# Buffer opening, slot ownership and issue order in the kernel's own list scheduler

A Trainium2 kernel in Tile, reviewed for correctness before it was run.

## The reference

~~~python
import math
import jax, jax.numpy as jnp
from jax import lax
import numpy as np
D_MODEL = 1024
BATCH = 1
SEQ = 512
DEPTH = 1
CHUNK = 64
RET_HEADS = 8
RET_QK_DIM = 64
RET_V_DIM = 128
DSA_HEADS = 8
DSA_HEAD_DIM = 64
DSA_KV_LATENT = 128
IDX_HEADS = 8
IDX_DIM = 64
IDX_TOPK = 256
Q_BLOCK = 128
N_BUCKETS = 32
MAX_DISTANCE = 128
N_GROUPS = 4
EXPERTS_PER_GROUP = 4
N_EXPERTS = N_GROUPS * EXPERTS_PER_GROUP
EXPERT_FF = 256
EXPERT_TOPK = 2
MOE_BLOCK = 4096
ROPE_BASE = 10000.0
NORM_EPS = 1e-6
GN_EPS = 1e-5
IN_SPLITS = (RET_HEADS * RET_QK_DIM, RET_HEADS * RET_QK_DIM, RET_HEADS * RET_V_DIM, RET_HEADS * RET_V_DIM,
             DSA_HEADS * DSA_HEAD_DIM, DSA_KV_LATENT, IDX_HEADS * IDX_DIM, IDX_DIM, IDX_HEADS)
D_IN = sum(IN_SPLITS)
kernel_name = "chunk_causal_retention_dsa_hmoe_block"
def _split_cols(z, sizes):
    offs, acc = [], 0
    for s in sizes[:-1]:
        acc += s
        offs.append(acc)
    return jnp.split(z, offs, axis=-1)
def rmsnorm(x, g):
    xf = x.astype(jnp.float32)
    y = xf * lax.rsqrt(jnp.mean(xf * xf, axis=-1, keepdims=True) + NORM_EPS)
    return (y * g.astype(jnp.float32)).astype(x.dtype)
def modulate(xn, shift, scale):
    return xn * (1.0 + scale[:, None, :]) + shift[:, None, :]
def rope(x, pos):
    d = x.shape[-1]
    freqs = ROPE_BASE ** (-jnp.arange(0, d, 2, dtype=jnp.float32) / d)
    ang = pos.astype(jnp.float32)[:, None] * freqs[None, :]
    cos = jnp.cos(ang)[None, :, None, :]
    sin = jnp.sin(ang)[None, :, None, :]
    x1, x2 = jnp.split(x.astype(jnp.float32), 2, axis=-1)
    return jnp.concatenate([x1 * cos - x2 * sin, x2 * cos + x1 * sin], axis=-1).astype(x.dtype)
def rel_bucket(rel):
    nb = N_BUCKETS // 2
    ret = (rel > 0).astype(jnp.int32) * nb
    n = jnp.abs(rel)
    max_exact = nb // 2
    nf = jnp.maximum(n, 1).astype(jnp.float32)
    large = max_exact + (jnp.log(nf / max_exact) / math.log(MAX_DISTANCE / max_exact)
                         * (nb - max_exact)).astype(jnp.int32)
    large = jnp.minimum(large, nb - 1)
    return ret + jnp.where(n < max_exact, n, large)
def retention_branch(q, k, v, g, gn_gain):
    B, S, H, dk = q.shape
    dv = v.shape[-1]
    N = S // CHUNK
    dt = q.dtype
    log_gamma = jnp.log(1.0 - 2.0 ** (-5.0 - jnp.arange(H, dtype=jnp.float32)))
    idx = jnp.arange(CHUNK, dtype=jnp.float32)
    intra_decay = jnp.exp(log_gamma[:, None, None] * jnp.abs(idx[:, None] - idx[None, :])).astype(dt)
    k_decay = jnp.exp(log_gamma[:, None] * (CHUNK - 1 - idx)[None, :]).astype(dt)
    q_decay = jnp.exp(log_gamma[:, None] * (idx + 1)[None, :]).astype(dt)
    chunk_decay = jnp.exp(log_gamma * CHUNK)
    qc = q.reshape(B, N, CHUNK, H, dk)
    kc = k.reshape(B, N, CHUNK, H, dk)
    vc = v.reshape(B, N, CHUNK, H, dv)
    scores = jnp.einsum('bnihd,bnjhd->bhnij', qc, kc) * intra_decay[None, :, None]
    o_intra = jnp.einsum('bhnij,bnjhe->bnihe', scores, vc)
    kv = jnp.einsum('bnjhd,hj,bnjhe->nbhde', kc, k_decay, vc)
    cd = chunk_decay.astype(kv.dtype)[None, :, None, None]
    def step(state, kv_n):
        return state * cd + kv_n, state
    _, prev = lax.scan(step, jnp.zeros((B, H, dk, dv), kv.dtype), kv)
    o_inter = jnp.einsum('bnihd,hi,nbhde->bnihe', qc, q_decay, prev)
    o = (o_intra + o_inter).reshape(B, S, H, dv).astype(jnp.float32)
    mu = jnp.mean(o, axis=-1, keepdims=True)
    var = jnp.mean(jnp.square(o - mu), axis=-1, keepdims=True)
    o = ((o - mu) * lax.rsqrt(var + GN_EPS)).reshape(B, S, H * dv) * gn_gain.astype(jnp.float32)
    return (jax.nn.silu(g.astype(jnp.float32)) * o).astype(dt)
def dsa_branch(q, k, v, qi, kidx, wi, rel_bias):
    B, S, H, dh = q.shape
    topk = min(IDX_TOPK, S // 4)
    nblk = S // Q_BLOCK
    key_chunk = jnp.arange(S, dtype=jnp.int32) // CHUNK
    idx_scale = (IDX_DIM ** -0.5) * (IDX_HEADS ** -0.5)
    kidx_f = kidx.astype(jnp.float32)
    def to_blocks(a):
        return a.reshape((B, nblk, Q_BLOCK) + a.shape[2:]).swapaxes(0, 1)
    def one_block(args):
        qb, qib, wb, start = args
        qpos = start + jnp.arange(Q_BLOCK, dtype=jnp.int32)
        qchunk = qpos // CHUNK
        s = jnp.einsum('bqhd,bkd->bqhk', qib.astype(jnp.float32), kidx_f)
        score = jnp.einsum('bqhk,bqh->bqk', jax.nn.relu(s), wb.astype(jnp.float32)) * idx_scale
        admissible = key_chunk[None, :] <= qchunk[:, None]
        score = jnp.where(admissible[None], score, -jnp.inf)
        _, sel = lax.top_k(score, topk)
        valid = key_chunk[sel] <= qchunk[None, :, None]
        kg = jax.vmap(lambda a, i: a[i])(k, sel)
        vg = jax.vmap(lambda a, i: a[i])(v, sel)
        logits = jnp.einsum('bqhd,bqkd->bqhk', qb, kg).astype(jnp.float32) * (dh ** -0.5)
        bias = rel_bias[rel_bucket(sel - qpos[None, :, None])].astype(jnp.float32)
        logits = logits + jnp.transpose(bias, (0, 1, 3, 2))
        logits = jnp.where(valid[:, :, None, :], logits, -jnp.inf)
        p = jax.nn.softmax(logits, axis=-1).astype(vg.dtype)
        return jnp.einsum('bqhk,bqkd->bqhd', p, vg)
    starts = jnp.arange(nblk, dtype=jnp.int32) * Q_BLOCK
    out = lax.map(one_block, (to_blocks(q), to_blocks(qi), to_blocks(wi), starts))
    return out.swapaxes(0, 1).reshape(B, S, H * dh)
def hier_moe(u, w_gr, b_gr, w_er, b_er, w1, w3, w2):
    B, S, D = u.shape
    T = B * S
    t = u.reshape(T, D)
    gl = (t @ w_gr + b_gr).astype(jnp.float32)
    pg = jax.nn.softmax(gl, axis=-1)
    gsel = jnp.argmax(gl, axis=-1)
    gp = jnp.take_along_axis(pg, gsel[:, None], axis=1)[:, 0]
    el = (t @ w_er + b_er).astype(jnp.float32).reshape(T, N_GROUPS, EXPERTS_PER_GROUP)
    el_sel = jnp.take_along_axis(el, gsel[:, None, None], axis=1)[:, 0]
    vals, ids = lax.top_k(el_sel, EXPERT_TOPK)
    wts = jax.nn.softmax(vals, axis=-1) * gp[:, None]
    eid = gsel[:, None].astype(jnp.int32) * EXPERTS_PER_GROUP + ids
    gates = jnp.einsum('tke,tk->te', jax.nn.one_hot(eid, N_EXPERTS, dtype=jnp.float32), wts).astype(u.dtype)
    blk = math.gcd(T, MOE_BLOCK)
    nb = T // blk
    def expert_block(args):
        xb, gb = args
        a = jnp.einsum('td,edf->tef', xb, w1)
        b = jnp.einsum('td,edf->tef', xb, w3)
        hid = jax.nn.silu(a) * b * gb[:, :, None]
        return jnp.einsum('tef,efd->td', hid, w2)
    y = lax.map(expert_block, (t.reshape(nb, blk, D), gates.reshape(nb, blk, N_EXPERTS)))
    return y.reshape(B, S, D)
def setup_inputs(seed: int = 0) -> dict:
    key = jax.random.key(seed)
    ks = jax.random.split(key, 24)
    f = jnp.float32
    L, D = DEPTH, D_MODEL
    RV = RET_HEADS * RET_V_DIM
    DV = DSA_HEADS * DSA_HEAD_DIM
    def nrm(k, shape, scale):
        return jax.random.normal(k, shape, f) * scale
    def gain(k, shape):
        return 1.0 + 0.05 * jax.random.normal(k, shape, f)
    return {
        "x": nrm(ks[0], (BATCH, SEQ, D), 1.0),
        "c": nrm(ks[1], (BATCH, D), 1.0),
        "w_ada": nrm(ks[2], (L, D, 6 * D), 0.5 * D ** -0.5),
        "b_ada": nrm(ks[3], (L, 6 * D), 0.01),
        "norm_mix_g": gain(ks[4], (L, D)),
        "w_in": nrm(ks[5], (L, D, D_IN), D ** -0.5),
        "ret_gn_g": gain(ks[6], (L, RV)),
        "dsa_kv_norm_g": gain(ks[7], (L, DSA_KV_LATENT)),
        "w_dsa_kv_up": nrm(ks[8], (L, DSA_KV_LATENT, 2 * DSA_HEAD_DIM), DSA_KV_LATENT ** -0.5),
        "rel_bias": nrm(ks[9], (N_BUCKETS, DSA_HEADS), 0.5),
        "w_ret_out": nrm(ks[10], (L, RV, D), RV ** -0.5),
        "w_dsa_out": nrm(ks[11], (L, DV, D), DV ** -0.5),
        "w_gate": nrm(ks[12], (L, D, 2 * D), D ** -0.5),
        "b_gate": nrm(ks[13], (L, 2 * D), 0.01),
        "w_o": nrm(ks[14], (L, D, D), D ** -0.5),
        "norm_ffn_g": gain(ks[15], (L, D)),
        "w_group_router": nrm(ks[16], (L, D, N_GROUPS), D ** -0.5),
        "b_group_router": nrm(ks[17], (L, N_GROUPS), 0.01),
        "w_expert_router": nrm(ks[18], (L, D, N_EXPERTS), D ** -0.5),
        "b_expert_router": nrm(ks[19], (L, N_EXPERTS), 0.01),
        "w_exp_gate": nrm(ks[20], (L, N_EXPERTS, D, EXPERT_FF), D ** -0.5),
        "w_exp_up": nrm(ks[21], (L, N_EXPERTS, D, EXPERT_FF), D ** -0.5),
        "w_exp_down": nrm(ks[22], (L, N_EXPERTS, EXPERT_FF, D), EXPERT_FF ** -0.5),
        "norm_final_g": gain(ks[23], (D,)),
    }
def reference(x, c, w_ada, b_ada, norm_mix_g, w_in, ret_gn_g, dsa_kv_norm_g, w_dsa_kv_up, rel_bias,
              w_ret_out, w_dsa_out, w_gate, b_gate, w_o, norm_ffn_g, w_group_router, b_group_router,
              w_expert_router, b_expert_router, w_exp_gate, w_exp_up, w_exp_down, norm_final_g):
    B, S, D = x.shape
    pos = jnp.arange(S, dtype=jnp.int32)
    h = x
    for l in range(DEPTH):
        mod = jax.nn.silu(c) @ w_ada[l] + b_ada[l]
        sh1, sc1, g1, sh2, sc2, g2 = jnp.split(mod, 6, axis=-1)
        u = modulate(rmsnorm(h, norm_mix_g[l]), sh1, sc1)
        z = u @ w_in[l]
        rq, rk, rv, rg, dq, dkv, iq, ik, iw = _split_cols(z, IN_SPLITS)
        rq = rope(rq.reshape(B, S, RET_HEADS, RET_QK_DIM), pos)
        rk = rope(rk.reshape(B, S, RET_HEADS, RET_QK_DIM), pos) * (RET_QK_DIM ** -0.5)
        y_ret = retention_branch(rq, rk, rv.reshape(B, S, RET_HEADS, RET_V_DIM), rg, ret_gn_g[l]) @ w_ret_out[l]
        lat = rmsnorm(dkv, dsa_kv_norm_g[l]) @ w_dsa_kv_up[l]
        dk, dv = jnp.split(lat, 2, axis=-1)
        y_dsa = dsa_branch(dq.reshape(B, S, DSA_HEADS, DSA_HEAD_DIM), dk, dv,
                           iq.reshape(B, S, IDX_HEADS, IDX_DIM), ik, iw, rel_bias) @ w_dsa_out[l]
        ga, gb = jnp.split(jax.nn.sigmoid(u @ w_gate[l] + b_gate[l]), 2, axis=-1)
        h = h + g1[:, None, :] * ((ga * y_ret + gb * y_dsa) @ w_o[l])
        u2 = modulate(rmsnorm(h, norm_ffn_g[l]), sh2, sc2)
        h = h + g2[:, None, :] * hier_moe(u2, w_group_router[l], b_group_router[l], w_expert_router[l],
                                         b_expert_router[l], w_exp_gate[l], w_exp_up[l], w_exp_down[l])
    return rmsnorm(h, norm_final_g)
_drawn_inputs = setup_inputs
def setup_inputs(seed=0):
    import zlib
    import numpy as np
    out = dict(_drawn_inputs(seed))
    spreads = {}
    factors = {'b_ada': 4.94,
     'norm_mix_g': 3.725,
     'ret_gn_g': 8.0,
     'dsa_kv_norm_g': 8.0,
     'rel_bias': 4.734,
     'b_gate': 8.0,
     'norm_ffn_g': 3.402,
     'b_group_router': 8.0,
     'b_expert_router': 35.953}
    for name, (base, spread) in spreads.items():
        noise = np.random.default_rng([zlib.crc32(name.encode()), seed]).standard_normal(out[name].shape)
        drawn = base * np.exp(spread * noise) if base else spread * noise
        out[name] = __import__('jax').numpy.asarray(drawn.astype(out[name].dtype))
    for name, factor in factors.items():
        out[name] = (out[name] * factor).astype(out[name].dtype)
    return out
~~~

## The kernel before

This version produced NaN or inf:

~~~text
NonfiniteError: the PE array's copy of I-628's weights has 266 nan elements, 1.62353515625%
~~~

Parts that the change does not touch are left out, as marked.

~~~python
import math
from contextlib import ExitStack
import numpy as np
import concourse.bass as bass
import concourse.tile as tile
from concourse import mybir
F32 = mybir.dt.float32
F16 = mybir.dt.float16
I32 = mybir.dt.int32
AF = mybir.ActivationFunctionType
OP = mybir.AluOpType
AX = mybir.AxisListType
PSUM = bass.MemoryType.PSUM
DRAM = bass.MemoryType.DRAM
S = 512
D = 1024
KT = D // 128
NT = S // 128
H = 8
E = 16
FF = 256
CHUNK = 64
TOPK = 128
WS = 64.0
IWS = 1.0 / WS
C_RQ, C_RK, C_RV, C_RG, C_DQ, C_DKV, C_IQ, C_IK, C_IW, C_END = (
    0, 512, 1024, 2048, 3072, 3584, 3712, 4224, 4288, 4296)
IDX_SCALE = (64 ** -0.5) * (8 ** -0.5)
BIG = 1.0e30
INADM = -2.0e38
TAKEN = -3.3e38
ROUNDS = 4
SLOTS = ROUNDS * E * 128
K_ID, K_TRI, K_CM, K_COS, K_SIN, K_OH, K_END = (0, 128, 256, 384, 896, 1408, 2048)
def shape_constants():
    k = np.zeros((128, K_END), np.float32)
    p = np.arange(128)
    k[:, K_ID:K_ID + 128] = np.eye(128)
    k[:, K_TRI:K_TRI + 128] = p[:, None] < p[None, :]
    k[:, K_CM:K_CM + 128] = np.where((p[:, None] < 64) & (p[None, :] >= 64), -BIG, 0.0)
    freqs = (10000.0 ** (-np.arange(0, 64, 2, dtype=np.float32) / np.float32(64))).astype(np.float32)
    ang = np.arange(S, dtype=np.float32)[None, :] * freqs[:, None]
    cos, sin = np.cos(ang), np.sin(ang)
    k[:, K_COS:K_COS + S] = np.concatenate([cos, cos, cos, cos])
    k[:, K_SIN:K_SIN + S] = np.concatenate([-sin, sin, -sin, sin])
    rel = np.arange(640) - 511
    n = np.abs(rel)
    nf = np.maximum(n, 1).astype(np.float32)
    large = 8 + (np.log(nf / np.float32(8)) / np.float32(math.log(16.0)) * np.float32(8)).astype(np.int32)
    bucket = np.where(rel > 0, 16, 0) + np.where(n < 8, n, np.minimum(large, 15))
    k[bucket, K_OH + np.arange(640)] = 1.0
    return k
def decay_constants():
    h = np.arange(H, dtype=np.float32)
    lg = np.log(1.0 - 2.0 ** (-5.0 - h)).astype(np.float32)
    j, i = np.arange(128)[:, None], np.arange(S)[None, :]
    same = (i // CHUNK) == (j // CHUNK)
    d = np.where(same, np.abs(i - j), i - j).astype(np.float32)
    m = np.exp(lg[:, None, None] * d[None]).astype(np.float32)
    return np.where((same | (d > 0))[None], m, np.float32(0)).astype(np.float32)
def consts():
    return {"kconst": shape_constants(), "kdecay": decay_constants()}
class Buf:
    def __init__(self, tag, queue, spare):
        self.tag, self.queue, self.spare, self.slot, self.left, self.free_at, self.hist = tag, queue, spare, None, 0, 0.0, []
        self.opened = False
class Slot:
    def __init__(self, tag, off, phase):
        self.tag, self.off, self.phase, self.live, self.over = tag, off, phase, None, []
class Tag:
    def __init__(self, space, size, places):
        self.space, self.size, self.undone, self.closed, self.queues, self.turn = space, size, 0, 0.0, {}, 0
        self.slots = [Slot(self, off, phase) for off, n, phase in places for off in range(off, off + n * size, size)]
class View:
    def __init__(self, buf, make, ap):
        self.buf, self.make, self.ap = buf, make, ap
    def _then(self, f):
        return View(self.buf, lambda base: f(self.make(base)), f(self.ap))
    def __getitem__(self, k):
        return self._then(lambda a: a[k])
    def rearrange(self, *a, **k):
        return self._then(lambda x: x.rearrange(*a, **k))
    def to_broadcast(self, s):
        return self._then(lambda x: x.to_broadcast(s))
    def bitcast(self, d):
        return self._then(lambda x: x.bitcast(d))
class Off:
    def __init__(self, ap):
        self.ap = ap
class Op:
    __slots__ = ("eng", "call", "args", "kw", "prio", "deps", "users", "ndep", "ready", "dur", "dma", "fin", "start",
                 "bufs", "table", "allocs", "acc", "done")
class Engine:
    def __init__(self, prog, name, real):
        self.prog, self.name, self.real = prog, name, real
    def __getattr__(self, method):
        f = getattr(self.real, method)
        return lambda *a, **k: self.prog.record(self, method, f, a, k)
TABLE = {AF.Exp: "exp", AF.Tanh: "exp", AF.Silu: "silu", AF.Sigmoid: "sigmoid"}
def shape_of(ap):
    n = 1
    for c in ap.shape[1:]:
        n *= c
    return n
class Program:
    LAT = {("PE", "DVE"): 200, ("PE", "ACT"): 200, ("DVE", "PE"): 205, ("ACT", "PE"): 230, ("DVE", "ACT"): 130,
           ("ACT", "DVE"): 145, ("DVE", "POOL"): 155, ("POOL", "DVE"): 70, ("DVE", "DVE"): 65, ("ACT", "ACT"): 65,
           ("POOL", "POOL"): 65, ("PE", "PE"): 0}
    def __init__(self, tc, sb, ps):
        self.tc, self.sb, self.ps = tc, sb, ps
        self.sbv = {F32: sb, F16: sb.bitcast(F16), I32: sb.bitcast(I32)}
        self.ops, self.tags, self.dram_hist, self.shift = [], [], {}, 0
        self.immediate = False
        self.clock = {}
        self.table = None
    def tag(self, space, size, *places):
        t = Tag(space, size, places)
        for o in self.tags:
            if o.space != space:
                continue
            for x in o.slots:
                for y in t.slots:
                    if x.off < y.off + size and y.off < x.off + o.size:
                        assert x.phase != y.phase, "slots overlap"
                        (y if x.phase < y.phase else x).over.append(x.tag if x.phase < y.phase else y.tag)
        self.tags.append(t)
        return t
    def base(self, tag, slot, n, dt):
        off = slot.off
        if tag.space == "PS":
            b = off // 2048
            v = self.ps[:, b:b + tag.size // 2048].rearrange("p a b -> p (a b)")
            return v if dt == F32 else v.bitcast(dt)
        e = 2 if dt == F16 else 4
        return self.sbv[dt][:, off // e:off // e + n]
    def tile(self, tag, shape, dt=F32, queue="", spare=0):
        n = 1
        for c in shape:
            n *= c
        assert n * (2 if dt == F16 else 4) <= tag.size, (n, tag.size)
        b = Buf(tag, tag.queues.setdefault(queue, [0, []]), spare)
        if not self.immediate:
            b.queue[1].append(b)
        else:
            b.slot = tag.slots[tag.turn % len(tag.slots)]
            tag.turn += 1
        def make(slot):
            v = self.base(tag, slot, n, dt)
            if tag.space == "PS":
                v = v[:, :n]
            if len(shape) == 2:
                v = v.rearrange("p (a b) -> p a b", b=shape[1])
            elif len(shape) == 3:
                v = v.rearrange("p (a b c) -> p a b c", b=shape[1], c=shape[2])
            return v
        return View(b, make, make(tag.slots[0]))
    def real(self, a):
        if isinstance(a, View):
            return a.make(a.buf.slot)
        if isinstance(a, Off):
            return bass.IndirectOffsetOnAxis(ap=self.real(a.ap), axis=0)
        return a
    @staticmethod
    def box(ap):
        e = mybir.dt.size(ap.dtype)
        d = [list(x) for x in ap.ap]
        return ap.offset, d, e
    def region(self, v):
        if isinstance(v, View):
            off, d, e = self.box(v.ap)
            ps = (self.sb if v.buf.tag.space == "SB" else self.ps).ap[0][0] * 4 // e
            p0, f0 = off // ps, off % ps
            f1 = f0 + sum((c - 1) * abs(s) for s, c in d[1:]) + 1
            if v.buf.tag.space == "PS":
                return v.buf.hist, (0, 128, f0 * e // 2048 * 2048, -(-f1 * e // 2048) * 2048), (p0, p0 + d[0][1], f0 * e, f1 * e)
            return v.buf.hist, (p0, p0 + d[0][1], f0 * e, f1 * e), None
        off, d, e = self.box(v)
        f1 = off + sum((c - 1) * abs(s) for s, c in d) + 1
        return self.dram_hist.setdefault(v.tensor.name, []), (0, 1, off * e, f1 * e), None
    def record(self, eng, method, f, a, k):
        if self.immediate:
            return f(*[self.real(x) for x in a], **{n: self.real(x) for n, x in k.items()})
        op = Op()
        op.eng, op.call, op.args, op.kw, op.done = eng.name, f, a, k, False
        op.prio, op.deps, op.users, op.bufs, op.allocs, op.table = len(self.ops) + self.shift, {}, [], [], [], None
        flat = [("in", x) for x in a] + [(n, x) for n, x in k.items()]
        if "out" not in k:
            flat[0] = ("out", flat[0][1])
        reads, writes = [], []
        for n, x in flat:
            if isinstance(x, Off):
                reads.append(x.ap)
            elif isinstance(x, View) or hasattr(x, "tensor"):
                (writes if n in ("out", "accum_out") else reads).append(x)
        op.acc = method == "matmul" and not k.get("start", True)
        for w, lst in ((False, reads), (True, writes)):
            for v in lst:
                hist, b, exact = self.region(v)
                keep = []
                for o, ob, ow, oe in hist:
                    hit = ob[0] < b[1] and b[0] < ob[1] and ob[2] < b[3] and b[2] < ob[3]
                    if hit and (w or ow) and o is not op and not o.done:
                        if o.eng == "PE" and op.eng == "PE" and w and ow:
                            op.deps[o] = min(op.deps.get(o, 0), 0)
                        else:
                            op.deps[o] = 1
                    if w and hit and b[0] <= ob[0] and ob[1] <= b[1] and b[2] <= ob[2] and ob[3] <= b[3] and exact is None:
                        continue
                    keep.append((o, ob, ow, oe))
                keep.append((op, b, w, exact))
                hist[:] = keep
                if isinstance(v, View) and v.buf not in op.bufs:
                    op.bufs.append(v.buf)
                    if not v.buf.opened:
                        op.allocs.append(v.buf)
                        v.buf.opened = True
                    if v.buf.left == 0:
                        v.buf.tag.undone += 1
                    v.buf.left += 1
        op.ndep = len(op.deps)
        for o in op.deps:
            o.users.append(op)
        self.cost(op, method, a, k, reads, writes)
        self.ops.append(op)
        return op
    def cost(self, op, method, a, k, reads, writes):
        ap = lambda v: v.ap if isinstance(v, View) else v
        ps = lambda v: isinstance(v, View) and v.buf.tag.space == "PS"
        op.dma = 0.0
        out = ap(writes[0])
        n = shape_of(out)
        if "dma" in method:
            tot = cnt = 0
            for v in (writes[0], [r for r in reads][0]):
                x = ap(v)
                e = mybir.dt.size(x.dtype)
                tot_v = 1
                for c in x.shape:
                    tot_v *= c
                tot = tot_v if not tot else min(tot, tot_v)
                run = x.shape[-1] if list(x.ap)[-1][0] == 1 else 1
                cnt = max(cnt, tot_v / run)
            tot *= mybir.dt.size(out.dtype)
            op.dma = max(tot, cnt * 157) / 360.0
            op.dur = 1040.0 if "indirect" in method else 550.0
            return
        if op.eng == "PE":
            f32 = ap(reads[0]).dtype == F32
            if method == "transpose":
                op.dur = 109.0 if f32 else 56.0
            else:
                op.dur = max(27.0, n / 2.4 * (4 if f32 else 1) + 2.5)
                if f32 and n < 128:
                    op.dur = 110.0
            return
        big = max([n] + [shape_of(ap(r)) for r in reads if r is not None])
        scal = sum(1 for r in reads[1:] if shape_of(ap(r)) == 1 and n > 1)
        if op.eng == "ACT":
            op.dur = (52.0 if ps(reads[0]) else 93.0) + big / 1.2 + (93 if scal else 0) + (93 if "accum_out" in k else 0)
            func = a[2] if len(a) > 2 else k["func"]
            op.table = TABLE.get(func)
        elif op.eng == "DVE":
            two = sum(1 for r in reads if shape_of(ap(r)) > 1) > 1
            fast = not two and not any(ps(v) for v in reads) and method in ("tensor_scalar", "tensor_copy", "memset")
            op.dur = 69.0 + big * (0.52 if fast else 1.042) + 61 * min(1, scal)
        else:
            if k.get("op") == OP.pow:
                op.dur = 300 + 165.0 * n
            elif method in ("memset", "iota", "tensor_scalar"):
                op.dur = 60 + 0.87 * n
            else:
                op.dur = 150 + 2.1 * n
    def can_alloc(self, op):
        t, got = 0.0, []
        for b in op.allocs:
            if b.queue[1][b.queue[0]] is not b:
                return None
            best, n = None, 0
            for s in b.tag.slots:
                if s in got or (s.live is not None and s.live.left) or any(o.undone for o in s.over):
                    continue
                n += 1
                f = max([0.0 if s.live is None else s.live.free_at] + [o.closed for o in s.over])
                if best is None or f < best[0]:
                    best = (f, s)
            if best is None or n <= b.spare:
                return None
            t = max(t, best[0])
            got.append(best[1])
        return t, got
    def run(self, slack=0.0):
        ops, self.ops = self.ops, []
        t0 = max(self.clock.values(), default=0.0)
        free = {e: t0 for e in ("PE", "ACT", "DVE", "POOL", "SP")}
        hw = dq = t0
        cand = {e: [] for e in free}
        for o in ops:
            o.ready = t0
            if not o.ndep:
                cand[o.eng].append(o)
        order = []
        left = len(ops)
        while left:
            best = None
            for e, lst in cand.items():
                fe = free[e]
                eb = None
                opts = []
                for o in lst:
                    if o.allocs:
                        r = self.can_alloc(o)
                        if r is None:
                            continue
                        s = max(fe, o.ready, r[0] + 100)
                        opts.append((s, o, r[1]))
                    else:
                        opts.append((max(fe, o.ready), o, None))
                if not opts:
                    continue
                s0 = min(x[0] for x in opts)
                if best is None or s0 < best[0]:
                    pick = min((x for x in opts if x[0] <= s0 + slack),
                               key=lambda x: (x[1].prio + (40 if x[1].table and x[1].table != self.table else 0)))
                    best = (s0, pick)
            assert best, "no instruction can be issued: %d left" % left
            s, o, got = best[1]
            cand[o.eng].remove(o)
            if got:
                for b, i in zip(o.allocs, got):
                    b.slot = i
                    i.live = b
                    b.queue[0] += 1
            d = o.dur
            if o.table and o.table != self.table:
                d += 1283
                self.table = o.table
            o.start = s
            if o.dma:
                if o.eng == "POOL":
                    free["POOL"] = s + d
                    ts = s + d + 700
                else:
                    hw = max(hw, s) + d
                    free[o.eng] = hw if o.eng == "SP" else s + 60
                    ts = hw + 600
                dq = max(dq, ts) + o.dma
                o.fin = dq + 900
            else:
                free[o.eng] = o.fin = s + d
            order.append(o)
            left -= 1
            for u in o.users:
                if o.dma:
                    lat = 0
                elif u.deps[o] == 0:
                    lat = 0
                else:
                    lat = self.LAT.get((o.eng, u.eng), 150)
                u.ready = max(u.ready, o.fin + lat)
                u.ndep -= 1
                if not u.ndep:
                    cand[u.eng].append(u)
            for b in o.bufs:
                b.left -= 1
                b.free_at = max(b.free_at, o.fin)
                if not b.left:
                    b.tag.undone -= 1
                    b.tag.closed = max(b.tag.closed, b.free_at)
        self.clock = dict(free)
        for o in order:
            o.done = True
            o.call(*[self.real(x) for x in o.args], **{n: self.real(x) for n, x in o.kw.items()})
        self.last = order
        return max(o.fin for o in order)
KB = 1024
ARENA = 207 * KB
def block(ctx, tc, A, out):
    nc = tc.nc
    ctx.enter_context(tc.manual_schedule())
    sb = ctx.enter_context(tc.tile_pool(name="sb", bufs=1))
    dram = ctx.enter_context(tc.tile_pool(name="scratch", bufs=1, space=DRAM))
    pp = ctx.enter_context(tc.tile_pool(name="psum", bufs=1, space=PSUM))
    arena = sb.tile([128, ARENA // 4], F32, name="arena")
    banks = pp.tile([128, 8, 512], F32, name="banks")
    R = Program(tc, arena, banks)
    T = R.tile
    PE, ACT, DVE, POOL, SP = (Engine(R, n, e) for n, e in (
        ("PE", nc.tensor), ("ACT", nc.scalar), ("DVE", nc.vector), ("POOL", nc.gpsimd), ("SP", nc.sync)))
    def stt(o, a, s, b, op0, op1, **k):
        return DVE.scalar_tensor_tensor(o, a, s, b, op0=op0, op1=op1, **k)
    def mm3(ps, ah, al, bh, bl, first, last):
        PE.matmul(ps, ah, bh, start=first, stop=False)
        PE.matmul(ps, ah, bl, start=False, stop=False)
        PE.matmul(ps, al, bh, start=False, stop=last)
    bias_row = dram.tile([8, 640], F32, name="bias_row")
    bias_rep = dram.tile([128, 8 * 640], F32, name="bias_rep")
    vec_row = dram.tile([4, D], F32, name="vec_row")
    u2row = dram.tile([S, 2 * D], F16, name="u2row")
    slot_src = dram.tile([E * 128, 1], I32, name="slot_src")
    more_src = dram.tile([SLOTS, 1], I32, name="more_src")
    y2row = dram.tile([2 * S, D], F32, name="y2row")
    x_t = A["x"].rearrange("b (t p) d -> (b t) p d", p=128)
    w_in = A["w_in"].rearrange("l (k p) n -> p (l k) n", p=128)
    w_ada = A["w_ada"].rearrange("l (p t) n -> p (l t) n", p=128)
    wg = A["w_gate"].rearrange("l (k p) n -> p (l k) n", p=128)
    wro = A["w_ret_out"].rearrange("l (k p) n -> p (l k) n", p=128)
    wdo = A["w_dsa_out"].rearrange("l (k p) n -> p (l k) n", p=128)
    wo = A["w_o"].rearrange("l (k p) n -> p (l k) n", p=128)
    Y, U, TMP = 64 * KB, 80 * KB, 128 * KB
    place = {0: 0, 4: TMP + 77 * KB}
    def fixed(shape, dt=F32, phase=0, n=1):
        size = (2 if dt == F16 else 4) * int(np.prod(shape))
        size += -size % 32
        t = R.tag("SB", size, (place[phase], n, phase))
        place[phase] += n * size
        return T(t, shape, dt) if n == 1 else t
    tW8 = R.tag("SB", 8 * KB, (8 * KB, 7, 0), (TMP, 5, 3), (TMP + 56 * KB, 1, 4), (Y, 2, 5))
    tY = R.tag("SB", 8 * KB, (Y, 2, 0))
    tU = R.tag("SB", 8 * KB, (U, 4, 0))
    tOT = R.tag("SB", 4 * KB, (U + 32 * KB, 2, 0))
    tK = R.tag("SB", 1 * KB, (U + 40 * KB, 3, 0))
    tAM = [None] + [R.tag("SB", 512 * (b + 1), (U + 43 * KB + (0, 0, 1024, 2560)[b], 1, 0)) for b in range(1, NT)]
    tXT = R.tag("SB", 4 * KB, (TMP, 4, 0))
    tXN = R.tag("SB", 16 * KB, (TMP + 16 * KB, 1, 0))
    tADA = R.tag("SB", 8 * KB, (TMP + 32 * KB, 3, 0))
    tSQ = R.tag("SB", 4 * KB, (TMP + 56 * KB, 2, 0))
    tACC = R.tag("SB", 1 * KB, (TMP + 64 * KB, 2, 0))
    tU32 = R.tag("SB", 2 * KB, (TMP + 66 * KB, 2, 0))
    tROW = R.tag("SB", 512, (TMP + 70 * KB, 1, 0))
    tOH = R.tag("SB", 2560, (TMP + 71 * KB, 1, 0))
    tBR = R.tag("SB", 2560, (TMP + 74 * KB, 1, 0))
    tCS = R.tag("SB", 4 * KB, (TMP, 1, 1))
    tF2 = R.tag("SB", 2 * KB, (TMP + 4 * KB, 10, 1))
    tH1 = R.tag("SB", 1 * KB, (TMP + 24 * KB, 8, 1))
    tQK = R.tag("SB", 6 * KB, (TMP + 32 * KB, 2, 1))
    tV = R.tag("SB", 4 * KB, (TMP + 44 * KB, 2, 1))
    tSM = R.tag("SB", 5 * KB, (TMP + 52 * KB, 2, 1))
    tM = R.tag("SB", 2 * KB, (TMP + 62 * KB, 2, 1))
    tSG = R.tag("SB", 2 * KB, (TMP + 66 * KB, 3, 1))
    tIK = R.tag("SB", 1 * KB, (TMP + 72 * KB, 2, 1))
    tSC = [None] + [R.tag("SB", 512 * (b + 1), (TMP + 74 * KB + (0, 0, 1024, 2560)[b], 1, 1)) for b in range(1, NT)]
    tDQ = R.tag("SB", 2 * KB, (TMP, 2, 2))
    tDH = R.tag("SB", 2 * KB, (TMP + 4 * KB, 2, 2))
    tBT = R.tag("SB", 4 * KB, (TMP + 8 * KB, 2, 2))
    tBM = R.tag("SB", 4 * KB, (TMP + 16 * KB, 2, 2))
    tLG = R.tag("SB", 4 * KB, (TMP + 24 * KB, 2, 2))
    tPT = R.tag("SB", 4 * KB, (TMP + 32 * KB, 2, 2))
    tGT = R.tag("SB", 2 * KB, (TMP + 40 * KB, 6, 2))
    tMA = R.tag("SB", 2 * KB, (TMP + 52 * KB, 2, 2))
    tMR = R.tag("SB", 8 * KB, (TMP + 56 * KB, 2, 2))
    tHH = R.tag("SB", 16 * KB, (U, 1, 4))
    tVEC = R.tag("SB", 4 * KB, (U + 16 * KB, 4, 4))
    tT4 = R.tag("SB", 4 * KB, (U + 32 * KB, 4, 4))
    tT4H = R.tag("SB", 4 * KB, (TMP + 40 * KB, 3, 4))
    tSA = R.tag("SB", 2 * KB, (TMP + 52 * KB, 2, 4))
    tXG = R.tag("SB", 4 * KB, (TMP + 64 * KB, 2, 4))
    tHT = R.tag("SB", 1 * KB, (TMP + 72 * KB, 2, 4))
    tSW = R.tag("SB", 768, (TMP + 74 * KB, 4, 4))
    tP0 = R.tag("PS", 2 * KB, (0, 6, 0))
    tP1 = R.tag("PS", 2 * KB, (12 * KB, 2, 0))
    tA = R.tag("PS", 2 * KB, (0, 2, 1))
    tF = R.tag("PS", 2 * KB, (4 * KB, 2, 1))
    tB = R.tag("PS", 2 * KB, (8 * KB, 4, 1))
    tL = R.tag("PS", 4 * KB, (8 * KB, 1, 2))
    tPTP = R.tag("PS", 2 * KB, (12 * KB, 2, 2))
    tB4 = R.tag("PS", 2 * KB, (8 * KB, 4, 4))
    def psa():
        return T(tA, [512])
    def psf():
        return T(tF, [512])
    def psb():
        return T(tB, [512])
    tST, tSX = fixed([40], n=3), fixed([8], n=4)
    ident = fixed([128])
    tri = fixed([128])
    cm = fixed([128])
    ones = fixed([128])
    col = fixed([81])
    sm0 = fixed([40])
    mhalf, silc, c8, Bc, ss, rs = (sm0[:, a:b] for a, b in ((0, 1), (1, 9), (9, 17), (17, 25), (25, 29), (29, 33)))
    DVE.memset(ones, 1.0)
    POOL.memset(mhalf, -0.5)
    def rstd(o, v, n, scale, eps):
        DVE.tensor_scalar(o, v, scale, eps, op0=OP.mult, op1=OP.add)
        POOL.tensor_tensor(o, o, mhalf.to_broadcast([128, n]), op=OP.pow)
    uh, ul, rth, rtl = (T(tU, [KT, S], F16) for _ in range(4))
    oth, otl = (T(tOT, [4, S], F16) for _ in range(2))
    def raw_tile():
        return T(tW8, [2048], F32, "raw", 1)
    def split(raw, n=2048):
        hl = T(tW8, [2, 2048], F16, "hl")
        wh, wl = hl[:, 0], hl[:, 1]
        for a in range(0, n, 1024):
            b = min(n, a + 1024)
            ACT.activation(wh[:, a:b], raw[:, a:b], AF.Copy, scale=WS)
            stt(wl[:, a:b], raw[:, a:b], WS, wh[:, a:b], OP.mult, OP.subtract)
        return wh, wl
    def chunk(parts):
        raw = raw_tile()
        n = 0
        for src in parts:
            m = src.shape[1] * src.shape[2]
            SP.dma_start(raw[:, n:n + m].rearrange("p (k n) -> p k n", n=src.shape[2]), src)
            n += m
        return split(raw, n)
    kx = A["kconst"]
    SP.dma_start(ident, kx[:, K_ID:K_ID + 128])
    xs = []
    xnT = T(tXN, [KT, S])
    for t in range(NT):
        xt = T(tXT, [D])
        SP.dma_start(xt, x_t[t])
        xs.append(xt)
    ACT.dma_start(c8, A["c"].rearrange("b (p t) -> p (b t)", p=128))
    rows = T(tROW, [128])
    for o, nm in ((0, "norm_mix_g"), (8, "b_ada"), (56, "b_gate"), (72, "ret_gn_g"), (80, "dsa_kv_norm_g")):
        v = A[nm].rearrange("l (r c) -> (l r) c", c=128)
        ACT.dma_start(rows[o:o + v.shape[0]], v)
    ada, wr = [], []
    for j in range(KT):
        ra = T(tADA, [8, 2, 128])
        for s in range(2):
            SP.dma_start(ra[:, :, s], w_ada[:, :, s * D + j * 128:s * D + (j + 1) * 128])
        rw = raw_tile()
        SP.dma_start(rw[:, :712], w_in[:, j, C_DKV:C_END])
        ada.append(ra)
        wr.append(rw)
    ohb = T(tOH, [640])
    SP.dma_start(ohb, kx[:, K_OH:K_END])
    SP.dma_start(tri, kx[:, K_TRI:K_TRI + 128])
    SP.dma_start(cm, kx[:, K_CM:K_CM + 128])
    ACT.activation(silc, c8, AF.Silu)
    pc = T(tP1, [512])
    PE.transpose(pc[:, :81], rows[:81], ident[:81, :81])
# ... lines 535 to 548 left out
    for j in range(KT):
# ... lines 550 to 554 left out
        pm = T(tP1, [512])
        PE.matmul(pm[:, 0:1], acc[:, 0:128], ones[:, 0:1], start=True, stop=True)
        PE.matmul(pm[:, 1:2], acc[:, 128:256], ones[:, 0:1], start=True, stop=True)
        ab = fixed([2])
        DVE.tensor_scalar(ab[:, 0:1], pm[:, 1:2], Bc[:, j:j + 1], col[:, j:j + 1], op0=OP.add, op1=OP.mult)
# ... lines 560 to 572 left out
    for a, b in ((0, 512), (512, 640)):
        p = T(tP1, [512])
        PE.matmul(p[:8, :b - a], rb[:32], ohb[:32, a:b], start=True, stop=True)
        ACT.activation(brow[:8, a:b], p[:8, :b - a], AF.Copy)
    SP.dma_start(bias_row, brow[:8])
# ... lines 578 to 614 left out
    iw = fixed([NT, 8])
    lat, lsq = f2(), f2()
    ACT.activation(lat, p_dkv, AF.Copy, scale=IWS)
    ACT.activation(lsq, p_dkv, AF.Square, scale=IWS)
    p = psb()
# ... lines 620 to 627 left out
    for t in range(NT):
        PE.matmul(p[:, t:t + 1], lsq[:, t * 128:(t + 1) * 128], ones[:, 0:1], start=True, stop=True)
    lr = fixed([NT])
    rstd(lr, p[:, :NT], NT, 1.0 / 128, 1e-6)
    p = psb()
    for t in range(NT):
        PE.matmul(p[:, t * 128:(t + 1) * 128], lr[:, t:t + 1].to_broadcast([128, 128]), ident, start=True, stop=True)
    stt(lat, lat, col[:, 80:81], p, OP.mult, OP.mult)
    p = psb()
    PE.matmul(p, wkv[:, 0:2].rearrange("p a d -> p (a d)"), lat, start=True, stop=True)
    hi_lo_psum(p, 1.0, dkh, dkl)
    p = psb()
    for t in range(NT):
        PE.matmul(p[:, t * 64:t * 64 + 64], lat[:, t * 128:(t + 1) * 128], wkv[:, 2], start=True, stop=True)
    ACT.activation(dvf, p[:, :256].rearrange("p (t d) -> p t d", d=64), AF.Copy)
    score = {}
    def scores(b):
        W = 128 * (b + 1)
        sc = score[b] = T(tSC[b], [W])
        for h in range(H):
            p = psb()
            q = iqs[:, h // 2, h % 2, b * 128:(b + 1) * 128]
            PE.matmul(p[:, :W], q, ikh[:, :W], start=True, stop=False)
            PE.matmul(p[:, :W], q, ikl[:, :W], start=False, stop=True)
            r = f2()
            ACT.activation(r[:, :W], p[:, :W], AF.Relu)
# ... lines 654 to 659 left out
    def topk(b):
        sc = score[b]
        for r in range(TOPK // 8):
            m8 = m8s[:, r % 2]
            DVE.max(out=m8, in_=sc)
            DVE.match_replace(out=sc, in_to_replace=m8, in_values=sc, imm_value=TAKEN)
        DVE.tensor_scalar(am[b], sc, -3.0e38, -BIG, op0=OP.is_gt, op1=OP.mult)
# ... lines 667 to 669 left out
    QK, V, SG = {}, {}, {}
# ... lines 671 to 708 left out
    MO = [0, 512, 896, 1152]
    def ret_attn(pr):
        qk, v = QK[pr], V[pr]
        for i in range(2):
            h = 2 * pr + i
            M = T(tM, [S])
# ... lines 715 to 764 left out
    def dsa(pr, wqh, wql):
# ... lines 766 to 775 left out
        for b in range(NT):
            W = 128 * (b + 1)
# ... lines 778 to 781 left out
            for i in range(2):
                q = dq[:, i, b * 128:(b + 1) * 128]
                PE.matmul(p[:, i, :W], q, dkh[:, :W], start=True, stop=False)
                PE.matmul(p[:, i, :W], q, dkl[:, :W], start=False, stop=True)
            t = T(tLG, [2, S])
            stt(t[:, :, :W], p[:, :, :W], 0.125, bm[:, :, :W], OP.mult, OP.add)
            sm = T(tSX, [3, 2])
            DVE.tensor_reduce(sm[:, 0], t[:, :, :W], axis=AX.X, op=OP.max, negate=True)
            for i in range(2):
                ACT.activation(t[:, i, :W], t[:, i, :W], AF.Exp, bias=sm[:, 0, i:i + 1], scale=1.0,
# ... lines 792 to 825 left out
    def mod_row(v, q):
# ... lines 827 to 834 left out
        p = psf()
        PE.matmul(p[0:1, :256], ones[:, 0:1], acc[:, 0], start=True, stop=True)
        ACT.activation(acc[0:1, 1], p[0:1, :256], AF.Copy)
        SP.dma_start(vec_row[v:v + 1, q * 256:(q + 1) * 256], acc[0:1, 1])
# ... lines 839 to 910 left out
    def first_max(v, oh, mx, tmp):
        DVE.tensor_reduce(mx, v, axis=AX.X, op=OP.max)
        c, m = tmp[:, 0:4], tmp[:, 4:5]
        stt(c, v, mx, prio, OP.is_equal, OP.mult)
        DVE.tensor_reduce(m, c, axis=AX.X, op=OP.max)
        DVE.tensor_scalar(oh, c, m, None, op0=OP.is_equal)
    def transposed(xT, rows):
# ... lines 918 to 926 left out
    for t in range(NT):
# ... lines 928 to 979 left out
        for q in range(t):
            PE.matmul(pr[:, :16], one16, sel[:, q], start=q == 0, stop=False)
        PE.matmul(pr[:, :16], tri16, sel[:, t], start=t == 0, stop=True)
        rk, rr, rnd = small(16), small(2), small(16)
        DVE.tensor_scalar(rnd, pr[:, :16], 128.0, None, op0=OP.is_ge)
# ... lines 985 to 992 left out
        for i in range(2):
            POOL.indirect_dma_start(out=slot_src[:, :], out_offset=Off(slots[:, t, i:i + 1]),
                                    in_=src[:, t, i:i + 1], in_offset=None,
                                    bounds_check=E * 128 - 1, oob_is_err=False)
        R.shift = 300
        ng1, ex, gs, dm, wt = small(1), small(4), small(1), small(1), small(2)
# ... lines 999 to 1010 left out
    most, nrf = w[:, 0:1], w[:, 1:2]
    DVE.tensor_reduce(most, pc[:, :16], axis=AX.X, op=OP.max)
    DVE.tensor_scalar(nrf, most, 129.0, 1.0, op0=OP.is_ge, op1=OP.add)
    stt(nrf, most, 257.0, nrf, OP.is_ge, OP.add)
# ... lines 1015 to 1027 left out
    def expert(es, row, dst, xr):
# ... lines 1029 to 1031 left out
        POOL.indirect_dma_start(out=xr.rearrange("p a d -> p (a d)"), out_offset=None, in_=u2row[:, :],
                                in_offset=Off(row), bounds_check=S - 1, oob_is_err=False)
        xT = t4h()
        transposed(xT, xr)
# ... lines 1036 to 1058 left out
        POOL.indirect_dma_start(out=y2row[:, :], out_offset=Off(dst), in_=y, in_offset=None,
                                bounds_check=2 * S - 1, oob_is_err=False)
    for e in range(E):
        expert(slice(e, e + 1), row_all[:, e:e + 1], dst_all[:, e:e + 1], xg[e % 2])
    assert place[0] <= 8 * KB and place[4] <= ARENA, place
    R.run()
    R.immediate = True
    nr = nc.values_load(R.real(nri[0:1, 0:1]), min_val=1, max_val=ROUNDS)
    with tc.If(nr > 1):
# ... lines 1068 to 1072 left out
        with tc.For_i(1, nr) as r:
            with tc.For_i(0, E) as e:
# ... lines 1075 to 1077 left out
                expert(bass.ds(e, 1), row, dst, xg[0])
    R.immediate = False
    o_t = out.rearrange("b (t p) d -> (b t) p d", p=128)
    y2 = y2row.rearrange("(t p a) d -> t p a d", p=128, a=2)
# ... lines 1082 to 1095 left out
_INS = ["x", "c", "w_ada", "b_ada", "norm_mix_g", "w_in", "ret_gn_g", "dsa_kv_norm_g", "w_dsa_kv_up", "rel_bias",
        "w_ret_out", "w_dsa_out", "w_gate", "b_gate", "w_o", "norm_ffn_g", "w_group_router", "b_group_router",
        "w_expert_router", "b_expert_router", "w_exp_gate", "w_exp_up", "w_exp_down", "norm_final_g"]
def kernel(**inputs):
    import concourse.bacc as bacc
    from concourse.bass_utils import run_bass_kernel_spmd
    nc = bacc.Bacc("TRN2", target_bir_lowering=False, num_devices=1)
    arrays = {"in_" + n: np.ascontiguousarray(inputs[n]) for n in _INS}
    arrays.update({"in_" + n: a for n, a in consts().items()})
    A = {n[3:]: nc.dram_tensor(n, a.shape, mybir.dt.from_np(a.dtype), kind="ExternalInput").ap()
         for n, a in arrays.items()}
    out = nc.dram_tensor("out_0", (1, S, D), F32, kind="ExternalOutput").ap()
# ... lines 1108 to 1113 left out
~~~

## The change

The kernel records its instructions, list-schedules them itself, and assigns each buffer a slot in one SBUF arena or one PSUM tile when the buffer's first recorded instruction issues. The change keeps that first instruction as `opener` and makes every other user of the buffer wait for it in the scheduling order. The new edge, class 2, orders issue only and adds no latency to the timing model. A new assertion checks that each buffer an issued instruction touches still owns its slot.

~~~diff
--- before.py
+++ after.py
@@ -62,9 +62,9 @@
     return {"kconst": shape_constants(), "kdecay": decay_constants()}
 class Buf:
     def __init__(self, tag, queue, spare):
         self.tag, self.queue, self.spare, self.slot, self.left, self.free_at, self.hist = tag, queue, spare, None, 0, 0.0, []
-        self.opened = False
+        self.opener = None
 class Slot:
     def __init__(self, tag, off, phase):
         self.tag, self.off, self.phase, self.live, self.over = tag, off, phase, None, []
 class Tag:
@@ -210,11 +210,13 @@
                 keep.append((op, b, w, exact))
                 hist[:] = keep
                 if isinstance(v, View) and v.buf not in op.bufs:
                     op.bufs.append(v.buf)
-                    if not v.buf.opened:
+                    if v.buf.opener is None:
                         op.allocs.append(v.buf)
-                        v.buf.opened = True
+                        v.buf.opener = op
+                    elif not v.buf.opener.done and v.buf.opener not in op.deps:
+                        op.deps[v.buf.opener] = 2
                     if v.buf.left == 0:
                         v.buf.tag.undone += 1
                     v.buf.left += 1
         op.ndep = len(op.deps)
@@ -349,19 +351,16 @@
                 free[o.eng] = o.fin = s + d
             order.append(o)
             left -= 1
             for u in o.users:
-                if o.dma:
-                    lat = 0
-                elif u.deps[o] == 0:
-                    lat = 0
-                else:
-                    lat = self.LAT.get((o.eng, u.eng), 150)
-                u.ready = max(u.ready, o.fin + lat)
+                if u.deps[o] < 2:
+                    lat = 0 if o.dma or u.deps[o] == 0 else self.LAT.get((o.eng, u.eng), 150)
+                    u.ready = max(u.ready, o.fin + lat)
                 u.ndep -= 1
                 if not u.ndep:
                     cand[u.eng].append(u)
             for b in o.bufs:
+                assert b.slot.live is b, (b.tag.size, b.left, o.call)
                 b.left -= 1
                 b.free_at = max(b.free_at, o.fin)
                 if not b.left:
                     b.tag.undone -= 1
~~~

## The check

The check is the build for the chip, then a run in the instruction-level simulator with its race detector on. The run must end, and the outputs must be finite and agree with the reference within bounds. The ways it can end:

A. it passes
B. a data race: two accesses to the same memory (SBUF, PSUM or DRAM) that nothing orders, a PSUM bank conflict among them
C. a semaphore race: a wait that different increments can meet, or an increment or clear that is not ordered with a wait and can change what the wait sees
D. deadlock or hang: instructions wait on each other for ever, whether the build finds the cycle, the simulator stops, or the run times out
E. NaN or inf turns up in an output or on the way
F. wrong values: finite, but they differ from the reference by more than the check allows
G. a read of memory that was never written or still holds another tile's data, or an access out of bounds
H. the build refuses the kernel: no space, an operand or instruction that the hardware rules do not allow, or a check of the builder such as low-precision accumulation
I. the chip stops the program with an error

## The review, before the run

**What the old failure says.** 266 of 16384 weights were NaN. If fp32 words are read as fp16, half of the elements are low mantissa halves, and about 1 in 32 of those has an all-ones exponent. That predicts 256, so the PE read an fp16 `hl` slot holding `raw` fp32 data.

`split` explains it. For n = 2048 it writes `wh[:, 0:1024]`, the opener, and later `wh[:, 1024:2048]`. The second write overlaps nothing in `hist`, and only the first is in `allocs`. While `can_alloc` returned None for the first, the second could issue into a slot not yet granted, and a later `raw` DMA then covered it. Two-part `raw` loads had the same hole.

**Does the edge close it?** `op.deps[v.buf.opener] = 2` is set before `op.ndep = len(op.deps)`, so it is counted once and released once through `o.users`.
- Self-edge: a second view of the same buffer in one instruction is skipped by `v.buf not in op.bufs`.
- A later real overlap overwrites 2 with 1. For PE after PE, `min(2, 0)` gives 0. Both are valid classes.
- An opener from an earlier `run()` has `done` set, so no edge to a finished instruction is left uncounted.
- All ops are recorded before `run()`, so `left` reaches 0 only after a buffer's last recorded op. The next opener of that slot issues after that.

**Hardware order.** The class 2 edge adds no `ready` time, so the model may start an op before its slot is free. Only the emission order matters. `arena` and `banks` are ordinary tiles, and Tile derives its waits from overlaps in that order. PSUM regions are widened to whole banks in `region`, so accumulation groups in one bank keep record order.

**Deadlock at `assert best`.** An opener always precedes its users in record order, so the new edges form no cycle by themselves.
- One queue: slots are granted in `T()` order, so early grants do not pass the queue head.
- `tW8` has 7 phase-0 slots and two queues. `raw` has spare 1, so at most six raws enter and one slot stays for `hl`. Each finished split returns its raw slot. With six `hl` live and one free, `raw6` waits. The six need their activations, whose `ra` loads use the separate `tADA`, so the matmuls should drain.
- Phases: one way to trouble is a non-opener that reads an earlier-phase buffer lying under its own slot. Its opener would wait for `undone == 0`, which cannot come. No visible tile does this, but the omitted lines could.

**The new assertion.** A buffer filled in the first `run()` and read only by the final recorded part has `left == 0` in between, so its slot could go to another buffer. The assertion would then stop the build. `fixed` tiles and the one-slot `tHH` are safe. `tVEC`, with four slots, depends on omitted lines.

**Immediate mode.** `T()` takes slots round robin without setting `live`. These ops are emitted after the first schedule and before the last, so Tile orders them. At 1024 assignments over 16 experts the average is 64, so the extra rounds are probably not entered.

**Other checks.**
- `rows[:81]` is fully covered by its five DMAs (8 + 48 + 16 + 8 + 1).
- `tL` gives each `i` its own bank, so `start=True` on one does not clear the other.
- `rstd` reads PSUM on DVE and runs `pow` on SBUF; the Trainium skill's PSUM page bars GpSimd from PSUM.
- TOPK = 128 matches min(256, 512 // 4).
- The change touches no arithmetic.

**Least trusted place.** Everything after the first wide projection: the old run stopped at I-628, so the late phases and the final part under this allocator are unproved here.

A 0.58, B 0.03, C 0.01, D 0.07, E 0.08, F 0.11, G 0.05, H 0.06, I 0.01

Forecast: A.

## The result

The version passed the check.

## Why

**What the pair of versions decides.** For edge classes 0 and 1 the rewritten latency lines compute what the old ones did. The new assertion can stop the build but cannot alter a program. The class 2 edge is therefore the only part of the change that can alter the emitted instructions. With it the NaN in the PE weights is gone.

**The hole that was closed.** Only the first recorded user of a buffer is in `op.allocs`, so only that op was held back by `can_alloc`. In `split` with n = 2048, the opener writes `wh[:, 0:1024]`. The write to `wh[:, 1024:2048]` overlaps nothing in `hist`, so it had no edge to the opener.

It could issue while the opener still lacked a slot. Calls are made after scheduling, with the slot granted later, so such an early write could land in bytes another buffer still held or would soon take. A later `raw` DMA could cover it before the matmul read it.

**Why the edge holds.** `op.deps[v.buf.opener] = 2` is placed before `op.ndep = len(op.deps)`, so it is counted, and `o.users` releases it once. Placed after that line, `ndep` would be one short and the op could again become a candidate early.

The guard `not v.buf.opener.done` keeps openers of the first `run()` out. Without it, a user in the final part would wait for an op that is never issued again, and `assert best` would stop the build.

A second view of the same buffer in one op is skipped by `v.buf not in op.bufs`, so no op waits for itself. A real overlap later replaces class 2 by 1 or 0, so data waits in the model are not weakened.

**Ownership.** `assert b.slot.live is b` runs for every buffer of every op issued in `run()`. It stayed silent through the build, so no scheduled op touched a slot its buffer did not own at issue. This also closes the worry about buffers carried from the first `run()` to the last. It does not cover immediate mode, which never sets `live`, nor a slot of another tag over the same bytes, which only the `over` test in `can_alloc` keeps out.

**Issue without latency.** Class 2 leaves `u.ready` alone, so the model may date a user before its opener. That affects modelled time and the picks made from it, but `order` still has the opener first, calls are made in that order, and Tile derives its waits on `arena` and `banks`. The race detector found nothing.

**No deadlock.** An opener precedes its users in record order, so these edges form no cycle alone. In `tW8`, phase 0 has seven slots and `raw` has spare 1, so a `raw` enters only if at least two slots are free. That leaves one for `hl`. The phase rules in `over` could still have blocked; the finished build shows that they did not.

**What is not settled.** Nothing shown ties I-628 to a buffer. The count fits fp32 bits read as fp16: of 16384 weights half are low halves, and 1 in 32 of those gives 256, against 266 seen. It is not a multiple of 128, so whole unwritten columns do not fit. The old version with the assertion was not run. Nor is it shown whether the runtime loop under `tc.If(nr > 1)` was entered; it needs an expert with at least 129 assignments, and the average is 64.

## On a chip

A simulator pass leaves open the speed, since the order comes from the kernel's own cost model in `cost` and `LAT`. The extra expert rounds also stay open if this input never entered them; that rests on the code, as no chip run is shown.

## The review in hindsight

The forecast was right. The deciding step was reading the 266 NaN as fp32 bits in an fp16 slot, then finding in `split` a second write with no overlap with the opener. From there the review checked the new edge where it could fail: counted before `ndep`, released once, no self-edge, no edge to an op that is already done.

The weak step is the `tW8` deadlock argument, which ends "so the matmuls should drain". That is an expectation rather than a count, and the lines left out did not allow more. The statement that "the PE read an fp16 `hl` slot holding `raw` fp32 data" is also firmer than the evidence: the count supports fp32 bits read as fp16, but no line shown ties I-628 to `hl`.

## What to carry to other kernels

In a home-made scheduler that gives a buffer its slot at its first user, check that every other user is ordered behind that one, including writers of disjoint parts, which overlap tracking does not connect. Check that a new edge is added before the dependency count is taken, and that it is left out for ops an earlier pass has issued. An assertion at issue time that the buffer still owns its slot tests this at build time. A small, ragged share of NaN in 16-bit data suggests another tile's bits more than whole unwritten columns; compare the count with what such bits would give, since arithmetic can make NaN too.
